# A change to a kernel

A Trainium2 kernel in raw Bass. Each change is traced through the code before it is run; then its result is given, and at the end why.

## The inputs

From the reference program:

~~~python
D_MODEL = 2048
BATCH = 1
SEQ = 256
DEPTH = 1
DEC_BATCH = 8
DEC_SEQ = 8
PAST_LEN = 2048
PAGE_SIZE = 128
N_HEADS = 16
HEAD_DIM = 64
N_KV = 4
GROUP = N_HEADS // N_KV
CMP_LEN = 32
CMP_STRIDE = 16
SEL_BLOCK = 64
SEL_TOP = 16
WINDOW = 512
Q_CHUNK = 64
WIN_QBLK = 128
SSM_WIDTH = D_MODEL // 2
SSM_GROUP = 16
SSM_NGROUPS = SSM_WIDTH // SSM_GROUP
SSM_STATE = 64
D_FF = ((-(-8 * D_MODEL // 3)) + 255) // 256 * 256
Q_COLS = N_HEADS * HEAD_DIM
KV_COLS = N_KV * HEAD_DIM
IN_COLS = Q_COLS + 6 * KV_COLS + 3 * N_HEADS + SSM_WIDTH + 2 * D_MODEL
EPS = 1e-6
NEG = -1e30
FORCE_SCORE = 1e4
kernel_name = 'nsa_s5_gated_hybrid_step'
~~~

The reference program's inputs, by name, type and shape:

~~~text
x_prompt: float32 [1, 256, 2048]
x_sample: float32 [8, 8, 2048]
cache_kv: float32 [1, 160, 128, 4, 4, 64]
state_win: float32 [1, 8, 512, 2, 4, 64]
state_ssm_re: float32 [1, 8, 64, 64]
state_ssm_im: float32 [1, 8, 64, 64]
page_table: int32 [8, 16]
g_mix: float32 [1, 2048]
w_in: float32 [1, 2048, 7728]
w_cmp_pe: float32 [1, 2, 32, 64]
w_cmp_pool: float32 [1, 2, 32]
w_cmp_phi: float32 [1, 2, 64, 64]
w_attn_out: float32 [1, 1024, 2048]
ssm_lam_re: float32 [1, 64, 64]
ssm_lam_im: float32 [1, 64, 64]
ssm_log_dt: float32 [1, 64]
ssm_b_re: float32 [1, 64, 64, 16]
ssm_b_im: float32 [1, 64, 64, 16]
ssm_c_re: float32 [1, 64, 16, 64]
ssm_c_im: float32 [1, 64, 16, 64]
ssm_d: float32 [1, 1024]
w_glu: float32 [1, 1024, 4096]
w_out: float32 [1, 2048, 2048]
g_ffn: float32 [1, 2048]
w_gate: float32 [1, 2048, 5632]
w_up: float32 [1, 2048, 5632]
w_down: float32 [1, 5632, 2048]
g_final: float32 [2048]
~~~

## The kernel

This version passes the check below. Parts that the changes do not touch are left out, as marked.

~~~python
from contextlib import ExitStack, contextmanager
import numpy as np
import concourse.bass as bass
from concourse import mybir
F32 = mybir.dt.float32
F32R = mybir.dt.float32r
I32 = mybir.dt.int32
ALU = mybir.AluOpType
ACT = mybir.ActivationFunctionType
AX_X = mybir.AxisListType.X
P = 128
DM = 2048
SEQ = 256
NB, NQ = 8, 8
NT = SEQ + NB * NQ
KT = DM // P
# ... lines 17 to 20 left out
NG, NS, CH = 64, 64, 16
# ... lines 22 to 27 left out
GH = NG // 2
# ... lines 29 to 75 left out
    at, cols = {}, 0
    for name, a in parts.items():
        at[name] = (cols, cols + a.shape[1])
# ... lines 79 to 92 left out
def build(nc, ins, outs):
# ... lines 94 to 98 left out
    with ExitStack() as ctx:
        def sb(name, shape, dt=F32):
            return ctx.enter_context(nc.sbuf_tensor(name, shape, dt))
        sems, blocks, used = {}, [0], []
        lasting = ("raw_landed", "hi_ready", "split_ready", "tile_full", "bank_free", "stored", "y_stored", "x_spilled", "half_early", "sg_out", "early_")
        def S(name):
            if name not in sems:
                sems[name] = nc.alloc_semaphore(name if name.startswith(lasting) else f"{name}_{blocks[0]}")
            return sems[name]
# ... lines 108 to 114 left out
        PS = [ctx.enter_context(nc.psum_tensor(f"bank{i}", [P, 512], F32)) for i in range(8)]
# ... lines 116 to 129 left out
        rstd = sb("rstd", [P, NT])
# ... lines 131 to 161 left out
        sg_dram = nc.dram_tensor("gate_scratch", [P, 32, NT], F32).ap()
# ... lines 163 to 192 left out
        def multiply(pe, job, i, s, hi, lo, k0=0, each=None, last=None, own=None, sides=None):
# ... lines 194 to 198 left out
            for side in sides:
                bank = PS[0 if job.joined else own if own is not None else s * job.wide + side]
                first = not (job.joined and s)
                final = not (job.joined and not s)
                for k in range(job.kt):
# ... lines 204 to 208 left out
                    at = k * job.width + side * P
# ... lines 210 to 268 left out
        actr = kept.enter_context(nc.sbuf_tensor("actr", [P, 2, KT, NT], F32R))
# ... lines 270 to 273 left out
        with ExitStack() as alias:
            alias.enter_context(nc.sbuf_tensor("w1_place", [P, 6 * KT * P], F32))
            raw3 = [alias.enter_context(nc.sbuf_tensor(f"half_raw{r}", [P, 8 * P], F32)) for r in range(3)]
            state_par = alias.enter_context(nc.sbuf_tensor("state_par", [P, 2560], F32))
        with ExitStack() as alias:
            alias.enter_context(nc.sbuf_tensor("unit_place", [P, 3840], F32))
            unit_in = alias.enter_context(nc.sbuf_tensor("unit_in", [P, 2056], F32))
        phase = ExitStack()
        with ExitStack() as alias:
            half_hi, half_lo = ([alias.enter_context(nc.sbuf_tensor(f"half_{kind}{s}", [P, 8 * P], F32R)) for s in range(2)]
                                for kind in ("hi", "lo"))
        open_weights(phase, "w1")
        open_arena(phase, "arena1")
        take = scratch()
        xrow = take(3 * DM).rearrange("p (t n) -> p t n", t=3)
        gT = take(NT)
        grow = take(P)
        junk = take(1024)
        diag = take(3 * P).rearrange("p (t n) -> p t n", t=3)
        rstdq = take(NT)
        pcol = take(4).rearrange("p (v m) -> p v m", v=2)
        pe32 = take(2 * P).rearrange("p (v d s) -> p v d s", v=2, d=2)
# ... lines 296 to 302 stand in the diff
                self.t0, self.n, self.early = t0, 2 * tiles, early
            def landing(self, n):
                return f"half_early{self.early}{n}" if n < 3 else f"w_landed{n % 3}"
        def half_load(eng, gates, n):
            if n >= 3:
                eng.wait_ge(S("w_split"), n - 2)
            col = C_MG + (gates.t0 + n // 2) * P
            eng.dma_start(raw3[n % 3][:, :].rearrange("p (k c) -> p k c", k=8),
                          w_in[(n % 2) * 1024:(n % 2 + 1) * 1024, col:col + P].rearrange("(k p) c -> p k c", p=P))\
                .then_inc(S(gates.landing(n)), 16)
        par = state_par[:, :]
        Cn = par[:, 0:2048].rearrange("p (r t d s) -> p r t d s", r=2, t=8, d=2)
        dcol = par[:, 2304:2304 + 2 * GH].rearrange("p (h g) -> p h g", h=2)
        par = xT[:, :, :].rearrange("p k n -> p (k n)")
# ... lines 317 to 319 left out
        Bn = par[:, 1024:2048].rearrange("p (r g c) -> p r g c", r=2, g=GH)
        tp = par[:, 2048:2560].rearrange("p (t g) -> p t g", t=16)
        gates = Gates(0, MG_S5, early="_s")
        with program() as block:
# ... lines 324 to 379 left out
            def _(pe):
# ... lines 381 to 399 left out
                for k in range(KT):
                    pe.wait_ge(S("h_ready"), k + 1)
                    for m, (w, x) in enumerate(((w_hi, 0), (w_hi, 1), (w_lo, 0))):
                        mm = pe.matmul(PS[0][:, 0:NT], w[0][:, k * P:(k + 1) * P], actr[:, x, k, :], start=k == 0 and m == 0,
# ... lines 404 to 407 left out
                multiply(pe, job_q[0], 0, 1, actr[:, 0], actr[:, 1])
                pe.wait_ge(S("gcol_copied"), 1)
                multiply(pe, job_q[0], 1, 0, actr[:, 0], actr[:, 1], own=2)
# ... lines 411 to 415 left out
                multiply(pe, job_q[0], 1, 1, actr[:, 0], actr[:, 1], own=3)
                for job in (job_q[1], job_u, job_gt, job_kv):
                    products(pe, job, actr[:, 0], actr[:, 1])
# ... lines 419 to 432 left out
                for a in range(3):
                    tr = nc.tensor.transpose(PS[2][:, a * GH:(a + 1) * GH], lamn[0:GH, a, :], ident[0:GH, 0:GH])
                tr.then_inc(S("lam_full"), 1)
            @block.scalar
            def _(act):
# ... lines 438 to 444 left out
                def turn(ks):
                    for k in ks:
# ... lines 447 to 449 left out
                        nc.scalar.activation(actr[:, 0, k, :], PS[4 + k % 4][:, 0:NT], ACT.Copy, scale=gcol[:, k:k + 1]).then_inc(S("h_hi_ready"), 1)
# ... lines 451 to 475 left out
                for a, lam in enumerate((lam_re, lam_im)):
                    act.dma_start(lamn[0:GH, a, :], lam[0].rearrange("(g h) p -> g (h p)", h=2)).then_inc(S("lam_landed"), 16)
                act.dma_start(ldn[0:GH, :], log_dt[0].rearrange("(g h) -> g h", h=2)).then_inc(S("lam_landed"), 16)
# ... lines 479 to 489 left out
            def _(dve):
# ... lines 491 to 497 left out
                def turn(ks):
                    for k in ks:
# ... lines 500 to 502 left out
                        V.scalar_tensor_tensor(out=actr[:, 1, k, :], in0=PS[4 + k % 4][:, 0:NT], scalar=gcol[:, k:k + 1],
                                               in1=actr[:, 0, k, :].bitcast(F32), op0=ALU.mult, op1=ALU.subtract).then_inc(S("h_ready"), 1)
# ... lines 505 to 521 left out
                V.tensor_copy(rstd[:, :], PS[7][:, 0:NT])
                V.tensor_scalar(rstdq, PS[7][:, 0:NT], SC, None, ALU.mult).then_inc(S("norm_order"), 1)
                dve.wait_ge(S("norm_order"), 3)
                def scale_in(job, dst, t0, by, own=False):
                    def read(i, s):
                        full(dve, job, i, s)
                        V.tensor_tensor(dst[:, bass.ds(i * 2 + (t0 + s), 1), :].rearrange("p a n -> p (a n)"), PS[2 * i + s if own else s][:, 0:NT],
                                        by, ALU.mult).then_inc(S(f"bank_free{s}"), 1)
                    return read
                def u_in(i, s):
                    full(dve, job_u, i, s)
                    V.tensor_tensor(uT[:, bass.ds(i * 2 + s, 1), :].rearrange("p o n -> p (o n)").rearrange("p (s a) -> p a s", s=L),
                                    PS[s][:, 0:NT].rearrange("p (a s) -> p a s", s=L), rstd[:, :].rearrange("p (a s) -> p a s", s=L),
                                    ALU.mult).then_inc(S(f"bank_free{s}"), 1)
                def gate_scale(i, s):
                    if s:
                        full(dve, job_gt, i, s)
                        V.tensor_tensor(gT[0:48, :], PS[0][0:48, 0:NT], rstd[0:48, :], ALU.mult).then_inc(S("bank_free0"), 1)
# ... lines 540 to 542 left out
                kv_scale = scale_in(job_kv, kvT, 0, rstd[:, :])
# ... lines 544 to 558 left out
                V.tensor_copy(lamn[0:GH, 2, :].rearrange("p (h s) -> p h s", h=2),
                              ldn[0:GH, :].unsqueeze(2).broadcast_to([GH, 2, 64])).then_inc(S("ldt_rows"), 1)
# ... lines 561 to 577 left out
                dve.wait_ge(S("first_split"), 2)
        phase.close()
        halves_w = phase.enter_context(ExitStack())
        halves_w.enter_context(nc.sbuf_tensor("halves_place", [P, 4 * 8 * P], F32R))
        mid = halves_w.enter_context(nc.sbuf_tensor("mid", [P, 8192], F32))
        halves_w.enter_context(nc.sbuf_tensor("half_raw_place", [P, 3 * 8 * P], F32))
        sgb = [sq[:, s, :] for s in range(2)]
        def half_round(act, gates, n):
            act.wait_ge(S(gates.landing(n)), 16 * max(n // 3, 1))
            if n >= 2:
                act.wait_ge(S("w_used"), n - 1)
            nc.scalar.copy(half_hi[n % 2][:, :], raw3[n % 3][:, :]).then_inc(S("w_rounded"), 1)
        def half_rest(dve, n):
            dve.wait_ge(S("w_rounded"), n + 1)
# ... lines 592 to 603 stand in the diff
                n = at[0]
                if n == gates.n:
                    return
                at[0] += 1
                pe.wait_ge(S("w_split"), n + 1)
                t, h = n // 2, n % 2
                if h == 0 and t == 1 and gates.t0:
                    pe.wait_ge(S("last_gate_read"), 1)
                if h == 0 and t >= 2:
# ... lines 613 to 619 stand in the diff
        def dense_act(act, gates, done=0):
            at = [0]
            if done:
                act.sem_inc(S("w_rounded"), done)
            else:
                half_round(act, gates, 0)
            def D():
                n = at[0]
                if n == gates.n:
                    return
                at[0] += 1
                if 1 <= n < gates.n - 2:
                    half_load(act, gates, n + 2)
                if done <= n + 1 < gates.n:
                    half_round(act, gates, n + 1)
                if n % 2 == 0 and n >= 2:
                    gate_store(act, gates, n // 2 - 1)
# ... lines 637 to 640 left out
        def dense_dve(dve, gates, done=0):
            at = [0]
            if done:
                dve.sem_inc(S("w_split"), done)
            else:
                half_rest(dve, 0)
            def D():
                n = at[0]
                if n == gates.n:
                    return
                at[0] += 1
                if n % 2 == 0 and n >= 2:
                    gate_out(dve, gates, n // 2 - 1)
                if done <= n + 1 < gates.n:
                    half_rest(dve, n + 1)
            return D
        gates_p = Gates(MG_S5, MG_ALL - MG_S5, early="_p")
        inner = phase.enter_context(ExitStack())
        inner.enter_context(nc.sbuf_tensor("state_par_place", [P, 2560], F32))
        open_arena(inner, "arena2")
        PG = 4
        NPART = GH // PG
        NPAR = GH
# ... lines 664 to 670 left out
        H0 = take_m(2 * NB * GH).rearrange("p (r b g) -> p r b g", r=2, b=NB)
        FinP = take_m(2 * GH).rearrange("p (r g) -> p r g", r=2)
        sc = take_m(3 * 2 * GH).rearrange("p (t r g) -> p t r g", t=3, r=2)
        urows = [take_m(L * PG * 32).rearrange("p (s c) -> p s c", s=L) for _ in range(2)]
        UTa = UTa_flat.rearrange("p (g n) -> p g n", g=GH)
        Bb = take(2 * GH * CH).rearrange("p (r g c) -> p r g c", r=2, g=GH)
        Ct = take(2 * GH * CH).rearrange("p (r g c) -> p r g c", r=2, g=GH)
        PK = take(2 * 9 * GH).rearrange("p (r k g) -> p r k g", r=2, k=9)
        NPI = take(9 * GH).rearrange("p (k g) -> p k g", k=9)
        NPR = take(9 * GH).rearrange("p (k g) -> p k g", k=9)
        RK = take(2 * GH * L).rearrange("p (r g s) -> p r g s", r=2, g=GH)
# ... lines 682 to 684 left out
        take_x = scratch(xT[:, :, :].rearrange("p k n -> p (k n)"), KT * NT)
        ea = take_x(NCH * 2 * GH).rearrange("p (c r g) -> p c r g", c=NCH, r=2)
        Ha = take_x(NCH * 2 * GH).rearrange("p (c r g) -> p c r g", c=NCH, r=2)
        take_ys = scratch(state_par[:, :], 2560)
        stg_fin = take_ys(2 * 3 * P).rearrange("p (r t n) -> p r t n", r=2, t=3)
        EB = [take_ys(256).rearrange("p (r s c) -> p r s c", r=2, s=L) for _ in range(4)]
        stg = [take_ys(256) for _ in range(2)]
        Q.append(state_par[:, 768:768 + 2 * PG * 9 * CH].rearrange("p (r g k c) -> p r g k c", r=2, g=PG, k=9))
        take_o = scratch(oT[:, :, :].rearrange("p k n -> p (k n)"), 8 * NT)
        t1_flat = take_o(PG * 9 * CH)
        t1 = t1_flat.rearrange("p (g k c) -> p g k c", g=PG, k=9)
        FinS = take_o(2 * NB * GH).rearrange("p (r b g) -> p r b g", r=2, b=NB)
        Ga.append(take_o(2 * PG * P).rearrange("p (h g n) -> p h g n", h=2, g=PG))
        dI = take_o(2 * PG * CH).rearrange("p (h g c) -> p h g c", h=2, g=PG)
# ... lines 699 to 704 stand in the diff
            @block.sync
            def _(sp):
                def spread_g(part):
                    sp.wait_ge(S("g_diag"), part + 1)
                    if part >= 2:
                        sp.wait_ge(S("y_full"), 2 * (part - 1))
                    for s in range(L):
                        sp.dma_start(Tt[part % 2][s * CH:(s + 1) * CH, :, :, s * CH:P].rearrange("p h g n -> p (h g) n"),
                                     Ga[part % 2][0:CH, :, :, 0:P - s * CH].rearrange("p h g n -> p (h g) n")).then_inc(S(f"t_landed{part % 2}"), 16)
                sp.wait_ge(S("t_zero"), 2)
                spread_g(0)
                spread_g(1)
                for part in range(NPART):
                    sp.wait_ge(S("y_copied"), 2 * (part + 1))
                    for side in range(2):
                        col = (part * PG + 2 * side) * 32
                        sp.dma_start(y_dram.rearrange("(a s) c -> a s c", s=L)[:, :, col:col + 64],
                                     urows[part % 2][64 * side:64 * side + NCH, :, 0:64]).then_inc(S(f"y_stored{part % 2}"), 16)
                    if part + 2 < NPART:
                        spread_g(part + 2)
                    if part == FIN_AT:
                        for r, (op, os) in enumerate(((sre_prompt, sre_sample), (sim_prompt, sim_sample))):
# ... lines 727 to 730 left out
                            sp.dma_start(op[0, 0].rearrange("(g h) p -> g (h p)", h=2), stg_fin[0:GH, r, 2, :]).then_inc(S("stored"), 16)
                sp.wait_ge(S("x_spilled"), 16)
            @block.gpsimd
            def _(pool):
                G = nc.gpsimd
                G.memset(Ha[:, 0, :, :], 0.0).then_inc(S("h_zero"), 1)
                pool.wait_ge(S("eb_ready"), GH)
# ... lines 738 to 750 left out
            def _(pe):
# ... lines 752 to 771 left out
                        tr = nc.tensor.transpose(bank[:, r * P:(r + 1) * P], EB[m % 4][:, r].rearrange("p s c -> p (s c)"), ident)
                    tr.then_inc(S("turned"), 1)
                def multiply_pair(m):
                    pe.wait_ge(S("e_staged"), m + 1)
                    if m >= 2:
                        pe.wait_ge(S("e_copied"), m - 1)
                    for h in range(2):
                        for r in range(2):
                            mm = pe.matmul(PS[6 + m % 2][h * 64:(h + 1) * 64, r * NCH:(r + 1) * NCH],
                                           stg[m % 2][:, r * P + h * 64:r * P + (h + 1) * 64],
                                           UTa[:, m, h * NCH:(h + 1) * NCH], start=True, stop=True)
                    mm.then_inc(S("e_full"), 1)
                for m in range(2):
                    turn_pair(m)
                for m in range(GH):
# ... lines 787 to 793 stand in the diff
                    for u in range(2):
                        n = 2 * part + u
                        if n >= 2:
                            pe.wait_ge(S("g_copied"), n - 1)
                        for r in range(2):
                            for side in range(2):
                                i = 2 * side + u
                                for h in range(2):
                                    rows, at = slice(h * 64, (h + 1) * 64), 64 * side + 32 * h
                                    mm = pe.matmul(PS[2 + u][at:at + CH, 0:P], Bb[rows, r, part * PG + i, :],
                                                   Q[part % 3][rows, r, i, 0:L, :].rearrange("p k c -> p (k c)"), start=r == 0, stop=r == 1)
                        mm.then_inc(S("g_full"), 1)
                def outputs_of(part):
                    pe.wait_ge(S(f"t_landed{part % 2}"), 128 * (part // 2 + 1))
                    for u in range(2):
# ... lines 809 to 811 left out
                        out = [[PS[4 + 2 * u + h][64 * side:64 * side + NCH, 0:P] for side in range(2)] for h in range(2)]
                        for h in range(2):
                            for side in range(2):
                                i = 2 * side + u
                                pe.matmul(out[h][side], UTa[:, part * PG + i, h * NCH:(h + 1) * NCH], Tt[part % 2][:, h, i, :],
                                          start=True, stop=False)
                        for r in range(2):
                            for side in range(2):
                                i = 2 * side + u
                                for h in range(2):
                                    rows = slice(h * 64, (h + 1) * 64)
                                    mm = pe.matmul(out[h][side], Ha[rows, :, r, part * PG + i],
                                                   Q[part % 3][rows, r, i, 1:L + 1, :].rearrange("p k c -> p (k c)"), start=False, stop=r == 1)
                        mm.then_inc(S("y_full"), 1)
                def turn_final():
                    pe.wait_ge(S("fin_ready"), 1)
                    pe.wait_ge(S("g_copied"), 2 * NPART)
                    for r in range(2):
                        for t in range(2):
                            nc.tensor.transpose(PS[2 + r][:, t * P:(t + 1) * P], FinS[:, r, 4 * t:4 * t + 4, :].rearrange("p b g -> p (b g)"), ident)
                        nc.tensor.transpose(PS[2 + r][0:GH, 256:384], FinP[:, r, :], ident).then_inc(S("fin_full"), 1)
                pe.wait_ge(S("e_copied"), GH)
# ... lines 834 to 848 left out
            def _(act):
# ... lines 850 to 863 left out
                            nc.scalar.copy(Ct[h * 64:(h + 1) * 64, r, b * 16:(b + 1) * 16, :],
                                           PS[4 + 2 * r + b][h * 64:(h + 1) * 64, :].rearrange("p (g h c) -> p g h c", h=2, c=CH)[:, :, h, :])
                act.wait_ge(S("h0_full"), 1)
                nc.scalar.copy(H0.rearrange("p r b g -> p (r b g)"), PS[3][:, :]).then_inc(S("ct_ready"), 1)
                for _ in range(4):
                    D()
                def copy_pair(m):
                    act.wait_ge(S("e_full"), m + 1)
                    nc.scalar.copy(ea[:, :, :, m].rearrange("p c r -> p r c"),
                                   PS[6 + m % 2][:, 0:2 * NCH].rearrange("p (r c) -> p r c", r=2)).then_inc(S("e_copied"), 1)
                for m in range(GH):
                    act.wait_ge(S("turned"), m + 1)
                    if m >= 2:
                        act.wait_ge(S("e_full"), m - 1)
# ... lines 878 to 884 stand in the diff
                def keep_taps(part):
                    if part >= 2:
                        act.wait_ge(S(f"t_landed{part % 2}"), 128 * (part // 2))
                    for u in range(2):
                        act.wait_ge(S("g_full"), 2 * part + u + 1)
                        for side in range(2):
                            for h in range(2):
                                at = 64 * side + 32 * h
                                ins = nc.scalar.copy(Ga[part % 2][0:CH, h, 2 * side + u, :], PS[2 + u][at:at + CH, 0:P])
                        ins.then_inc(S("g_copied"), 1)
                keep_taps(0)
                keep_taps(1)
                for _ in range(SCAN // 2 + 1):
                    D()
                for part in range(NPART):
                    if part >= 2:
                        act.wait_ge(S(f"y_stored{part % 2}"), 32 * (part // 2))
                    for u in range(2):
                        act.wait_ge(S("y_full"), 2 * part + u + 1)
                        for h in range(2):
                            ins = nc.scalar.copy(urows[part % 2][0:64 + NCH, :, u * 32 + h * CH:u * 32 + (h + 1) * CH],
                                                 PS[4 + 2 * u + h][0:64 + NCH, 0:P].rearrange("p (s c) -> p s c", s=L))
                        ins.then_inc(S("y_copied"), 1)
                    for _ in range(PART_D[part] - 1):
                        D()
                    if part + 2 < NPART:
                        keep_taps(part + 2)
                    D()
                for n in range(3):
                    act.wait_ge(S("w_split"), gates.n - 2 + n)
                    half_load(act, gates_p, n)
            @block.vector
            def _(dve):
                V = nc.vector
                order = [0]
                def link(ins):
                    order[0] += 1
                    ins.then_inc(S("s5_order"), 1)
                    dve.wait_ge(S("s5_order"), order[0])
                D = dense_dve(dve, gates, done=2)
                D()
                V.tensor_copy(tp[:, 0:3, :], PS[2][:, 0:96].rearrange("p (a g) -> p a g", a=3)).then_inc(S("lam_ready"), 1)
                dve.wait_ge(S("lam_ready"), 1)
                dve.wait_ge(S("dt_ready"), 1)
                V.tensor_tensor(tp[:, 4, :], tp[:, 0, :], tp[:, 3, :], ALU.mult).then_inc(S("arg_ready"), 1)
                link(V.tensor_tensor(tp[:, 5, :], tp[:, 1, :], tp[:, 3, :], ALU.mult))
                link(V.tensor_scalar(tp[:, 7, :], tp[:, 5, :], float(1 / (2 * np.pi)), MAGIC, ALU.mult, ALU.add))
# ... lines 932 to 957 left out
                for k in (1, 2, 4):
                    a, ks = [pw4[:, t, 0:k, :] for t in range(4)], slice(1, k + 1)
                    top_r, top_i = (PK[:, r, k, :].unsqueeze(1).broadcast_to([P, k, GH]) for r in range(2))
# ... lines 961 to 1010 left out
                            dve.wait_ge(S("y_full"), 2 * (part - 2))
                        V.tensor_tensor(q[:, 0], rows(0), spread(PK[:, 0]), ALU.mult)
                        link(V.tensor_tensor(t1, rows(1), spread(NPI), ALU.mult))
                        link(V.tensor_tensor(q[:, 0], q[:, 0], t1, ALU.add))
                    if 1 in rows_of:
                        V.tensor_tensor(q[:, 1], rows(0), spread(NPI), ALU.mult)
                        link(V.tensor_tensor(t1, rows(1), spread(NPR), ALU.mult))
                        V.tensor_tensor(q[:, 1], q[:, 1], t1, ALU.add).then_inc(S("q_ready"), 1)
                for m in range(3):
                    spread_pair(m)
                    if m:
                        D()
                make_b(slice(8, GH))
                for m in range(GH):
                    if m + 3 < GH:
# ... lines 1026 to 1032 stand in the diff
                a8r = PK[:, 0, L, :].unsqueeze(1).broadcast_to([P, 2, GH])
                link(V.tensor_copy(Ha[:, NPC:NCH, :, :].rearrange("p b r g -> p r b g"), H0))
                def state_step(state, extra, out):
                    V.tensor_tensor(sc[:, 0], a8r, state, ALU.mult)
                    V.tensor_tensor(sc[:, 1, 0, :], NPI[:, L, :], state[:, 1, :], ALU.mult)
                    link(V.tensor_tensor(sc[:, 1, 1, :], PK[:, 1, L, :], state[:, 0, :], ALU.mult))
                    link(V.tensor_tensor(sc[:, 2], sc[:, 0], extra, ALU.add))
                    link(V.tensor_tensor(out, sc[:, 2], sc[:, 1], ALU.add))
                for n in range(SCAN):
                    state_step(Ha[:, n], ea[:, n], Ha[:, n + 1])
                    if n % 2:
                        D()
                dve.sem_inc(S("h_done"), 1)
                D()
                make_q(2)
                def final_states():
# ... lines 1049 to 1051 left out
                    pr, npi, pi = (x[:, L, :].unsqueeze(1).broadcast_to([P, NB, GH]) for x in (PK[:, 0], NPI, PK[:, 1]))
# ... lines 1053 to 1059 left out
                def keep_final():
                    for r in range(2):
                        dve.wait_ge(S("fin_full"), r + 1)
                        V.tensor_copy(stg_fin[:, r, 0:2, :], PS[2 + r][:, 0:256].rearrange("p (t n) -> p t n", t=2))
                        V.tensor_copy(stg_fin[0:GH, r, 2, :], PS[2 + r][0:GH, 256:384]).then_inc(S("fin_copied"), 1)
# ... lines 1065 to 1097 left out
        NW = len(work)
        kv_turns = [(t, c) for t in range(3) for c in (0, 1, 2)]
        gates = gates_p
        QP, RQ = 4, 4
        NQUAD = NPG // QP
        EARLY = 2 * QP
# ... lines 1104 to 1124 left out
        with program() as block:
            @block.sync
            def _(sp):
                sp.dma_start(ptab[0:1, :], page_table.rearrange("b g -> (b g)").rearrange("(o n) -> o n", o=1)).then_inc(S("ptab_landed"), 16)
                sp.wait_ge(S("turned_dve"), 5)
                sp.wait_ge(S("turned_act"), 4)
                for t in range(2):
                    sp.dma_start(kvr_prompt[0, 0, t * P:(t + 1) * P].rearrange("t a g d -> t (a g d)"),
                                 kvp[:, t, 0:1024]).then_inc(S("kv_stored"), 16)
                    sp.dma_start(win_prompt[0, 0, t * P:(t + 1) * P].rearrange("t a g d -> t (a g d)"),
                                 kvp[:, t, 1024:1536]).then_inc(S("kv_stored"), 16)
                sp.dma_start(kvr_sample[0].rearrange("b t a g d -> (b t) (a g d)"), kvp[0:64, 2, 0:1024]).then_inc(S("kv_stored"), 16)
                for b in range(NB):
                    sp.dma_start(win_sample[0, b, WIN - NQ:WIN].rearrange("t a g d -> t (a g d)"),
                                 kvp[b * NQ:(b + 1) * NQ, 2, 1024:1536]).then_inc(S("kv_stored"), 16)
                sp.wait_ge(S("kv_stored"), 13 * 16)
                for m in range(2):
# ... lines 1142 to 1150 stand in the diff
            def _(pool):
                nc.gpsimd.memset(Gp, 0.0).then_inc(S("pads_zero"), 1)
                nc.gpsimd.memset(Vbd, 0.0).then_inc(S("pads_zero"), 1)
                nc.gpsimd.tensor_copy(ks[:, 0:2, :], kvT[:, 4:6, SEQ:NT]).then_inc(S("qs_ready"), 1)
                nc.gpsimd.tensor_copy(ks[:, 2:4, :], kvT[:, 8:10, SEQ:NT]).then_inc(S("qs_ready"), 1)
                for b in range(2):
                    pool.wait_ge(S(f"y_stored{b}"), 32 * (NPART // 2))
                nc.gpsimd.memset(Pc, 0.0).then_inc(S("pads_zero"), 1)
                nc.gpsimd.memset(pw[:, :, 0:31], 0.0)
                nc.gpsimd.memset(pw[:, :, 40:64], 0.0)
                nc.gpsimd.tensor_copy(pw[:, :, 31:32], poolw[:, :, 1, 0:1])
                nc.gpsimd.tensor_copy(pw[:, :, 39:40], poolw[:, :, 0, 7:8])
                nc.gpsimd.tensor_tensor(pw[:, :, 32:39], poolw[:, :, 0, 0:7], poolw[:, :, 1, 1:8], ALU.add)
                for b in range(NB):
                    for g in range(2):
                        nc.gpsimd.tensor_tensor(qst[b][:, g, :].rearrange("p (h n q) -> p h n q", h=2, n=4),
                                                qT[:, 4 * g:4 * g + 4, SEQ + b * NQ:SEQ + (b + 1) * NQ].unsqueeze(1).broadcast_to([P, 2, 4, NQ]),
                                                C("half").unsqueeze(2).unsqueeze(3).broadcast_to([P, 2, 4, NQ]), ALU.mult).then_inc(S("queries_staged"), 1)
                pool.wait_ge(S("queries_staged"), 2 * NB)
                pool.wait_ge(S("kv_stored"), 13 * 16)
                pool.wait_ge(S("w_used"), gates.n)
                nc.gpsimd.tensor_copy(u_q, qT[:, :, 0:P]).then_inc(S("unit_staged"), 1)
                for br in range(2):
                    nc.gpsimd.tensor_copy(u_k[br], kvT[:, 4 + 4 * br:6 + 4 * br, 0:P]).then_inc(S("unit_staged"), 1)
                pool.wait_ge(S("unit_staged"), 3)
# ... lines 1176 to 1182 stand in the diff
                        nc.scalar.copy(kvp[0:TOK[t], t, c * 512:(c + 1) * 512], PS[4 + n % 4][0:TOK[t], :]).then_inc(S("turned_act"), 1)
                for b in range(2):
                    act.wait_ge(S(f"y_stored{b}"), 32 * (NPART // 2))
                D = dense_act(act, gates)
                D()
                D()
                act.wait_ge(S("pads_zero"), 3)
                act.wait_ge(S("ppool_ready"), 1)
                nc.scalar.activation(Gp[:, :, 0:NC_P], pl[:, :, 0:NC_P], ACT.Gelu_apprx_tanh).then_inc(S("pgelu_ready"), 1)
                D()
                for qt in range(2):
                    act.wait_ge(S("pc_shifted"), qt + 1)
                    nc.scalar.activation(Sc, Sc, ACT.Exp).then_inc(S("pc_exp"), 1)
                    D()
                    if qt == 0:
                        D()
                    act.wait_ge(S("pct_full"), qt + 1)
                    nc.scalar.copy(PcT, PS[7][:, :]).then_inc(S("pct_copied"), 1)
                    D()
                D()
                for n in range(NW + 1):
                    if n < NW:
                        KE = P * (work[n][0] + 1)
                        for h in range(4):
                            if h % 2 == 0:
                                act.wait_ge(S("pmax_ready"), 2 * n + h // 2 + 1)
# ... lines 1209 to 1215 stand in the diff
                        if m == 0:
                            act.wait_ge(S("stored"), 6 * 16)
                        if m >= 2:
                            act.wait_ge(S("o_full"), m - 1)
                        for kb in range(work[m][0] + 1):
                            ins = nc.scalar.copy(PTs[m % 2][:, kb].rearrange("p h q -> p (h q)"), PS[4 + kb][:, :])
                        ins.then_inc(S("pt_copied"), 1)
                end_act(act, gates)
            @block.tensor
            def _(pe):
                for n, (t, c) in enumerate(kv_turns):
                    if n >= 4:
                        pe.wait_ge(S(("turned_dve", "turned_act")[n % 2]), n // 2 - 1)
                    for j in range(4):
# ... lines 1230 to 1268 left out
                                       Vbd[:, g].rearrange("p n d -> p (n d)"), start=True, stop=True)
                    mm.then_inc(S("pco_full"), 1)
                D()
                pe.wait_ge(S("pco_done"), 2)
                for n in range(NW + 2):
                    if n < NW:
                        qt, br, c, s = work[n]
                        KE = P * (qt + 1)
                        if n:
                            pe.wait_ge(S("s_read"), 2 * n)
                        for j in range(2):
                            for pair in range(2):
                                a = pair * 64
                                mm = pe.matmul(PS[2 + pair][:, j * 256:j * 256 + KE],
                                               qT[a:a + 64, 4 * c + 2 * s + j, qt * P:(qt + 1) * P],
# ... lines 1284 to 1289 stand in the diff
                        qt = work[m][0]
                        pe.wait_ge(S("p_ready"), m + 1)
                        if m:
                            pe.wait_ge(S("pt_copied"), m)
                        for kb in range(qt + 1):
                            for h in range(4):
                                tr = nc.tensor.transpose(PS[4 + kb][:, h * P:(h + 1) * P], Sb[m % 2][:, h, kb * P:(kb + 1) * P], ident)
                        tr.then_inc(S("pt_full"), 1)
                    if n >= 2:
                        m = n - 2
                        qt, br, c, s = work[m]
                        pe.wait_ge(S("pt_copied"), m + 1)
                        if m >= 2:
                            pe.wait_ge(S("o_done"), m - 1)
                        for h in range(4):
                            g = 2 * c + h // 2
                            for kb in range(qt + 1):
                                mm = pe.matmul(PS[6 + m % 2][:, h * 64:(h + 1) * 64], PTs[m % 2][:, kb, h, :],
                                               kvp[:, kb, (768 if br == 0 else 1280) + g * 64:(768 if br == 0 else 1280) + (g + 1) * 64],
                                               start=kb == 0, stop=kb == qt)
                        mm.then_inc(S("o_full"), 1)
                pe.wait_ge(S("o_done"), NW)
                for c in range(2):
                    for j in range(4):
                        tr = nc.tensor.transpose(PS[2 + c][:, j * P:(j + 1) * P],
                                                 oacc[1][:, 2 * (4 * c + j):2 * (4 * c + j) + 2, :].rearrange("p h d -> p (h d)"), ident)
                    tr.then_inc(S("ot_full"), 1)
# ... lines 1317 to 1324 stand in the diff
                    ins.then_inc(S("p_order"), 1)
                    dve.wait_ge(S("p_order"), order[0])
                for n, (t, c) in enumerate(kv_turns):
                    if n % 2 == 0:
                        dve.wait_ge(S("turn_full"), n + 1)
                        V.tensor_copy(kvp[0:TOK[t], t, c * 512:(c + 1) * 512], PS[4 + n % 4][0:TOK[t], :]).then_inc(S("turned_dve"), 1)
                for b in range(2):
                    dve.wait_ge(S(f"y_stored{b}"), 32 * (NPART // 2))
                D = dense_dve(dve, gates)
                dve.wait_ge(S("ppool_full"), 1)
                parts = PS[6][:, 0:P].rearrange("p (a m c) -> p a m c", a=4, m=2)
                for v in range(2):
                    V.tensor_scalar(pl[:, 2 * v:2 * v + 2, 0:NC_P], parts[:, 2 * v:2 * v + 2, 0, 0:NC_P], pec[:, v:v + 1], None, ALU.add).then_inc(S("p_order"), 1)
                order[0] += 2
# ... lines 1339 to 1378 left out
                D()
                dve.wait_ge(S("pco_done"), 2)
                for n in range(NW + 2):
                    if n < NW:
                        qt, br, c, s = work[n]
                        KE = P * (qt + 1)
                        if n >= 2:
                            dve.wait_ge(S("pt_full"), n - 1)
                        for pair in range(2):
                            dve.wait_ge(S("s_full"), 2 * n + pair + 1)
                            for h in (2 * pair, 2 * pair + 1):
                                ins = V.scalar_tensor_tensor(out=Sb[n % 2][:, h, 0:KE], in0=C("distp")[:, SEQ - KE:SEQ], scalar=-slope(4 * (2 * c + pair) + 2 * s + h % 2),
                                                             in1=PS[2 + pair][:, (h % 2) * 256:(h % 2) * 256 + KE], op0=ALU.mult, op1=ALU.add)
                            ins.then_inc(S("s_read"), 1)
# ... lines 1393 to 1398 stand in the diff
                        qt, br, c, s = work[m]
                        dve.wait_ge(S("o_full"), m + 1)
                        dve.wait_ge(S("p_ready"), m + 1)
                        link(V.reciprocal(rs[:, m, :], rs[:, m, :]))
                        gains = gN[:, qt, (br + 1) * NH + 8 * c:(br + 1) * NH + 8 * c + 8].rearrange("p (g n) -> p g n", g=2)[:, :, 2 * s:2 * s + 2]
                        link(V.tensor_tensor(wgt[:, m, :].rearrange("p (g n) -> p g n", g=2), rs[:, m, :].rearrange("p (g n) -> p g n", g=2), gains, ALU.mult))
                        link(V.tensor_tensor(ot[m % 2], PS[6 + m % 2][:, 0:256].rearrange("p (h d) -> p h d", h=4),
                                             wgt[:, m, :].unsqueeze(2).broadcast_to([P, 4, 64]), ALU.mult))
                        held_o = oacc[qt][:, 8 * c:8 * c + 8, :].rearrange("p (g n) d -> p g n d", g=2)[:, :, 2 * s:2 * s + 2, :]
                        V.tensor_tensor(held_o, held_o, ot[m % 2].rearrange("p (g n) d -> p g n d", g=2), ALU.add).then_inc(S("o_done"), 1)
                gate_out(dve, gates, gates.n // 2 - 1)
                for c in range(2):
                    dve.wait_ge(S("ot_full"), c + 1)
                    V.tensor_copy(oT[:, 4 * c:4 * c + 4, P:2 * P], PS[2 + c][:, :].rearrange("p (j q) -> p j q", j=4)).then_inc(S("ot_ready"), 1)
# ... lines 1413 to 1438 left out
        def held(at):
            return first_quads[at] if at < EARLY // QP else quad[at % RQ]
# ... lines 1441 to 1464 left out
        u_o = rstd[:, 0:256].rearrange("p (h d) -> p h d", h=4)
# ... lines 1466 to 1469 left out
        actr = phase.enter_context(nc.sbuf_tensor("act2", [P, 2, KT, NT], F32R))
# ... lines 1471 to 1483 left out
        hi, lo = actr[:, 0], actr[:, 1]
        REST = 1536
        EIGHT = 8 * NT
        y_hi, y_lo = actr[:, 0, 0:8], actr[:, 0, 8:16]
# ... lines 1488 to 1496 left out
        def page_wait(eng, n):
            loads = n // RP + (n % RP >= EARLY)
# ... lines 1499 to 1526 left out
        with program() as block:
            @block.sync
            def _(sp):
# ... lines 1530 to 1547 left out
                for q in range(EARLY // QP, RQ):
# ... lines 1549 to 1592 left out
            def _(pool):
# ... lines 1594 to 1601 left out
                def gates(dst, at, name):
                    pool.dma_start(dst, sg_dram[:, at:at + 4, :]).then_inc(S(name), 16)
                for s in range(2):
                    pool.wait_ge(S(f"sg_out{s}"), 16 * (MG_ALL // 2))
# ... lines 1606 to 1970 left out
            def _(act):
# ... lines 1972 to 2134 left out
                def round_m(t):
                    act.wait_ge(S("m_ready"), KT + t + 1)
                    A.copy(actr[:, 0, t, :], xT[:, t, :]).then_inc(S("m_rounded"), 1)
# ... lines 2138 to 2194 left out
                def silu(c):
                    def read(i, s):
                        n = FK * c + i
                        if s == 0 and n == 0:
                            act.wait_ge(S("mean_ready"), 1)
                            A.activation(rstd[:, :], rstd[:, :], ACT.Sqrt).then_inc(S("root_ready"), 1)
# ... lines 2201 to 2205 left out
                        else:
                            act.wait_ge(S("hid_ready2"), n + 1)
                            A.copy(actr[:, 0, i, :], tmp).then_inc(S("hid_rounded"), 1)
# ... lines 2209 to 2235 left out
            def _(dve):
# ... lines 2237 to 2436 left out
                def rest_m(t):
                    dve.wait_ge(S("m_rounded"), t + 1)
                    V.tensor_tensor(actr[:, 1, t, :], xT[:, t, :], actr[:, 0, t, :].bitcast(F32), ALU.subtract).then_inc(S("m_split"), 1)
                def during_ao(i, s):
# ... lines 2441 to 2444 left out
                    for side, part in enumerate((tmp, tg)):
                        ins = V.tensor_tensor(part, PS[2 * s + side][:, 0:NT], ga[:, t + side, :], ALU.mult)
                    ins.then_inc(S(f"bank_free{s}"), 1)
                    dve.wait_ge(S(f"bank_free{s}"), job_ao.base + i + 2)
                    for side, part in enumerate((tmp, tg)):
                        V.tensor_tensor(xT[:, t + side, :], xT[:, t + side, :], part, ALU.add).then_inc(S("m_ready"), 1)
# ... lines 2451 to 2466 left out
                def gated(c):
                    def read(i, s):
                        n = FK * c + i
                        if s == 0 and n == 0:
                            dve.wait_ge(S("ss_full"), 1)
                            V.tensor_scalar(rstd[:, :], PS[7][:, 0:NT], 1.0 / DM, EPS, ALU.mult, ALU.add).then_inc(S("mean_ready"), 1)
                            dve.wait_ge(S("root_ready"), 1)
                            link(V.reciprocal(rstd[:, :], rstd[:, :]))
                        full(dve, job_ffn[c], i, s)
                        if s == 0:
                            if n:
                                dve.wait_ge(S("silu_ready"), n)
                            V.tensor_tensor(tg, PS[0][:, 0:NT], rstd[:, :], ALU.mult).then_inc(S("bank_free0"), 1)
                            dve.wait_ge(S("bank_free0"), job_ffn[c].base + i + 2)
                            dve.sem_inc(S("gate_scaled"), 1)
                        else:
                            if n:
                                dve.wait_ge(S("hid_ready"), n)
                            V.tensor_tensor(tmp, PS[1][:, 0:NT], rstd[:, :], ALU.mult).then_inc(S("bank_free1"), 1)
# ... lines 2486 to 2489 left out
                            V.tensor_tensor(actr[:, 1, i, :], tmp, actr[:, 0, i, :].bitcast(F32), ALU.subtract).then_inc(S("hid_ready"), 1)
# ... lines 2491 to 2538 left out
~~~

## The check

Each version is built for the chip and then run in the instruction-level simulator with its race detector on. The run must end, and the outputs must be finite and agree with the reference within bounds. A version can fail by a data race, a semaphore race, a deadlock, NaN or inf, wrong values, a read of memory that it has not written, or a refusal by the build. The simulator fills memory that was never written with NaN and refuses most reads of bytes that still belong to an earlier tile.

## Change 1, to the kernel above

~~~diff
--- before.py
+++ after.py
@@ -296,7 +296,7 @@
         pl32 = take(2)
         TOK = [P, P, NT - 2 * P]
         HALF = DM // 2
-        MG_S5 = 24
+        MG_S5 = 23
         MG_ALL = 32
         class Gates:
             def __init__(self, t0, tiles, early=""):
@@ -592,12 +592,14 @@
             nc.vector.tensor_tensor(half_lo[n % 2][:, :], raw3[n % 3][:, :], half_hi[n % 2][:, :].bitcast(F32), ALU.subtract).then_inc(S("w_split"), 1)
         def gate_out(dve, gates, t):
             dve.wait_ge(S("w_used"), 2 * t + 2)
-            if gates.t0 + t >= 2:
-                dve.wait_ge(S(f"sg_out{t % 2}"), 16 * ((gates.t0 + t) // 2))
-            nc.vector.tensor_tensor(sgb[t % 2], PS[t % 2][:, 0:NT], rstd[:, :], ALU.mult).then_inc(S("gate_read"), 1)
+            at = gates.t0 + t
+            if at >= 2:
+                dve.wait_ge(S(f"sg_out{at % 2}"), 16 * (at // 2))
+            nc.vector.tensor_tensor(sgb[at % 2], PS[at % 2][:, 0:NT], rstd[:, :], ALU.mult).then_inc(S("gate_read"), 1)
         def gate_store(act, gates, t):
+            at = gates.t0 + t
             act.wait_ge(S("gate_read"), t + 1)
-            act.dma_start(sg_dram[:, gates.t0 + t, :], sgb[t % 2]).then_inc(S(f"sg_out{t % 2}"), 16)
+            act.dma_start(sg_dram[:, at, :], sgb[at % 2]).then_inc(S(f"sg_out{at % 2}"), 16)
         def dense_pe(pe, gates):
             at = [0]
             def D():
@@ -613,7 +615,7 @@
                     pe.wait_ge(S("gate_read"), t - 1)
                 for k in range(8):
                     for m, (w, x) in enumerate(((half_hi, 0), (half_hi, 1), (half_lo, 0))):
-                        mm = pe.matmul(PS[t % 2][:, 0:NT], w[h][:, k * P:(k + 1) * P], actr[:, x, 8 * h + k, :],
+                        mm = pe.matmul(PS[(gates.t0 + t) % 2][:, 0:NT], w[h][:, k * P:(k + 1) * P], actr[:, x, 8 * h + k, :],
                                        start=h == 0 and k == 0 and m == 0, stop=h == 1 and k == 7 and m == 2)
                 mm.then_inc(S("w_used"), 1)
             return D
@@ -699,6 +701,7 @@
         tb = QT_flat[:, 0:1024].rearrange("p (t g c) -> p t g c", t=2, g=GH)
         pw4 = QT_flat[:, 1024:1536].rearrange("p (t k g) -> p t k g", t=4, k=4)
         SCAN = NPC - 1
+        SCAN_D = range(1, GH - 4, 2)
         PART_D = (2, 2, 1, 1, 1, 1, 1, 1)
         FIN_AT = NPART - 2
         with program() as block:
@@ -787,7 +790,7 @@
                     if m + 2 < GH:
                         turn_pair(m + 2)
                     multiply_pair(m)
-                    if m % 2:
+                    if m in SCAN_D:
                         D()
                 def taps(part):
                     pe.wait_ge(S("q_ready"), part + 1)
@@ -878,7 +881,7 @@
                     nc.scalar.copy(stg[m % 2], PS[4 + m % 2][:, 0:256]).then_inc(S("e_staged"), 1)
                     if m >= 2:
                         copy_pair(m - 2)
-                    if m % 2:
+                    if m in SCAN_D:
                         D()
                 for m in (GH - 2, GH - 1):
                     copy_pair(m)
@@ -1026,7 +1029,7 @@
                         spread_pair(m + 3)
                     if m in (10, 14, 18, 22):
                         make_q((m - 10) // 8, rows_of=((m - 10) // 4 % 2,))
-                    if m % 2:
+                    if m in SCAN_D:
                         D()
                 dve.wait_ge(S("e_copied"), GH)
                 dve.wait_ge(S("h_zero"), 1)
@@ -1142,9 +1145,11 @@
                     load_recent_keys(sp, m, f"early_recent{m}")
                     load_new(sp, m, f"early_recent{m}")
                 sp.wait_ge(S("ptab_landed"), 16)
-                sp.wait_ge(S("w_used"), gates.n)
-                for n in range(EARLY):
+                sp.wait_ge(S("w_used"), gates.n - 1)
+                for n in (1, 2, 4, 5, 0, 3, 6, 7):
                     q, j = n // QP, n % QP
+                    if n == 0:
+                        sp.wait_ge(S("w_used"), gates.n)
                     load_page(sp, early[:, ((1 - q) * QP + j) * 1024:((1 - q) * QP + j + 1) * 1024], n, f"early_quad{q}")
                 sp.dma_start(early[:, 8192:10240], kbias[:, 0:PAST]).then_inc(S("early_bias"), 16)
             @block.gpsimd
@@ -1176,7 +1181,8 @@
             @block.scalar
             def _(act):
                 act.wait_ge(S("last_gate_read"), 1)
-                act.dma_start(sg_dram[:, MG_S5 - 1, :], sgb[1]).then_inc(S("sg_out1"), 16)
+                side = (MG_S5 - 1) % 2
+                act.dma_start(sg_dram[:, MG_S5 - 1, :], sgb[side]).then_inc(S(f"sg_out{side}"), 16)
                 for n, (t, c) in enumerate(kv_turns):
                     if n % 2:
                         act.wait_ge(S("turn_full"), n + 1)
@@ -1209,7 +1215,7 @@
                             ins = nc.scalar.activation(Sb[n % 2][:, h, 0:KE], Sb[n % 2][:, h, 0:KE], ACT.Exp,
                                                        bias=nmx[:, n, h:h + 1], accum_out=rs[:, n, h:h + 1])
                         ins.then_inc(S("p_ready"), 1)
-                        D()
+                    D()
                     if n >= 1:
                         m = n - 1
                         act.wait_ge(S("pt_full"), m + 1)
@@ -1284,6 +1290,7 @@
                                                kvT[a:a + 64, 4 + 4 * br + c, 0:KE], start=True, stop=True)
                                 if j:
                                     mm.then_inc(S("s_full"), 1)
+                    if n <= NW:
                         D()
                     if 1 <= n <= NW:
                         m = n - 1
@@ -1317,8 +1324,9 @@
             @block.vector
             def _(dve):
                 V = nc.vector
-                dve.wait_ge(S("sg_out1"), 16 * ((MG_S5 - 1) // 2))
-                V.tensor_tensor(sgb[1], PS[1][:, 0:NT], rstd[:, :], ALU.mult).then_inc(S("last_gate_read"), 1)
+                side = (MG_S5 - 1) % 2
+                dve.wait_ge(S(f"sg_out{side}"), 16 * ((MG_S5 - 1) // 2))
+                V.tensor_tensor(sgb[side], PS[side][:, 0:NT], rstd[:, :], ALU.mult).then_inc(S("last_gate_read"), 1)
                 order = [0]
                 def link(ins):
                     order[0] += 1
@@ -1393,6 +1401,7 @@
                             dve.wait_ge(S("s_read"), 2 * n + pair + 1)
                             V.tensor_reduce(nmx[:, n, 2 * pair:2 * pair + 2], Sb[n % 2][:, 2 * pair:2 * pair + 2, 0:KE], AX_X, ALU.max, negate=True)\
                                 .then_inc(S("pmax_ready"), 1)
+                    if n <= NW:
                         D()
                     if n >= 2:
                         m = n - 2
~~~

### Trace

1. The hunks in order.
- `MG_S5` goes from 24 to 23: `gates.n` 48 to 46, `gates_p` starts at tile 23 with n 16 to 18.
- `gate_out` and `gate_store` pick `sgb`, `PS[0/1]` and `sg_out` by the global tile `at`.
- The `dense_pe` bank becomes `(t0 + t) % 2`.
- `SCAN_D = range(1, 28, 2)` gives 14 `D()` calls instead of 16 in the pair loop, on PE, ACT and DVE.
- SP: pages 1, 2, 4, 5 load into `early` after `w_used >= n - 1`, the rest after `w_used >= n`.
- ACT stores tile 22 from `sgb[0]` on `sg_out0`.
- ACT `D()` runs for every n in 0..NW; PE and DVE `D()` run for n <= NW.
- DVE reads the last S5 gate from `PS[0]` into `sgb[0]`.

2. Do the `D()` calls in the S5 block cover 46 halves?
- ACT, printed: 4 + 14 + (`SCAN // 2 + 1`) + sum(`PART_D`).
- L = 8 (128 = 8·16), so NPC = 32, SCAN = 31, giving 16. `PART_D` sums to 10, so the total is 44.
- The old total on the same lines was 46 against 48. Two more calls stand in lines left out, and both sides fall by 2.
- The closing waits `w_split >= gates.n - 2 + n` are 44, 45, 46. `half_rest(n+1)` brings `w_split` to 46 at call n = 44, which is enough.
- All three engines drop the same two calls (m = 29, 31), so the D index at every later point shifts equally.

3. Is `raw3` rotation right with n = 46?
- Half h uses `raw3[h % 3]`. The last halves 43, 44, 45 use slots 1, 2, 0.
- The early loads for `gates_p`: n = 0 writes `raw3[0]` after `w_split >= 44`, n = 1 writes `raw3[1]` after 45, n = 2 writes `raw3[2]` after 46.
- With 48 halves, `gates.n - 2 + n` = 46, 47, 48 meant halves 45, 46, 47 were split, on slots 0, 1, 2. That matched exactly.
- With 46, `w_split >= 44` means halves 0..43 are split. Slot 0 was last read by half 42 but is still due for half 45.

4. When does ACT reach that loop?
- It comes after all of ACT's `D()` calls. Half 45 was loaded at n = 43 (`1 <= 43 < 44`, `half_load(45)` into `raw3[0]`) and rounded at n = 44 after its landing wait, with an increment on `w_rounded`.
- DVE `half_rest(45)` reads `raw3[45 % 3 = 0]` after `w_rounded >= 46` and brings `w_split` to 46.
- ACT's early load n = 0: `act.wait_ge(S("w_split"), gates.n - 2 + n)` is 44, then `half_load(act, gates_p, 0)` writes `raw3[0]`. For n < 3 `half_load` has no wait of its own.
- So the DMA write of `raw3[0]` is ordered only after `half_rest(43)`, not after `half_rest(45)` which reads it.

5. Does another ACT wait imply `w_split >= 46`?
- `half_round(45)` waits `w_used >= 44`, which follows PE's wait `w_split >= 44`. That is not enough.
- ACT's last `D()` is n = 45. It loads nothing (45 is not below 44) and rounds nothing (46 is not below 46). n is odd, so there is no `gate_store`. It has no wait.
- ACT call n = 44 does `gate_store(21)`, waiting `gate_read >= 22`. In DVE's `D()` at n = 44, `gate_out(21)` is issued first and `half_rest(45)` second, so the increment comes before the read of `raw3[0]`.
- In the part loop each of parts 2..7 has one `D()` at its end. Call 45 follows part 7 and call 44 follows part 6. In part 7 ACT waits `y_stored1` and `y_full >= 15, 16`.
- PE `outputs_of(7)` could follow PE's `D()` n = 45, which waits `w_split >= 46`. The PE order stands in lines 834 to 848, left out.
- If PE mirrors ACT, PE calls n = 44 (waiting `w_split >= 45`) before `outputs_of(7)` and n = 45 after it. Then `y_full >= 16` implies only `w_split >= 45`, half 44 on slot 2.
- `outputs_of(7)` also needs `t_landed1`, through `g_diag`, and `q_ready` for part 7 from DVE. For `g_diag` part 7, SP issues `spread_g(7)` during part 5. DVE emits `q_ready` for part 7 before its call n = 44. The DVE order is in lines left out.
- No printed line orders the load after `half_rest(45)`. The printed wait is two counts short for slot 0.

6. The other two early loads.
- n = 1 writes slot 1, last read by half 43. It needs 44 and waits 45, so it is safe.
- n = 2 writes slot 2, last read by half 44. It needs 45 and waits 46, also safe.
- There is a second conflict on slot 0: ACT's own `half_round(45)` reads `raw3[0]`. The wait for 44 does not cover its completion either, unless a later chain through PE or DVE does.

7. `sg_out` counts.
- `gate_out` at tile `at` waits `16 * (at // 2)` on its own parity, which counts all earlier tiles of that parity.
- Tile 22 waits `sg_out0 >= 176`: tiles 0..20 even are 11 stores. In the S5 block the last `gate_store` is n = 44, tile 21, so all 11 are issued.
- Tile 23 waits `sg_out1 >= 176` (tiles 1..21), and tile 24 waits 192, which includes the store of tile 22.
- The totals are 16 even and 16 odd, matching `16 * (MG_ALL // 2)`.

8. Banks in the prompt block.
- Tile 22 sits in `PS[0]`. `gates_p` t = 0 is tile 23 in `PS[1]`, whose last content, tile 21, was read in the previous block.
- t = 1 is tile 24 in `PS[0]`, guarded by `pe.wait_ge(S("last_gate_read"), 1)`. For t >= 2, `gate_read >= t - 1` frees the bank of t - 2.

9. `D()` count in the prompt block.
- ACT has 2 + 1 + 3 + 2 + 1 = 9 calls before the loop, and previously NW in it. The earlier need of 16 against NW = 8 or so leaves one spare; `work` is left out.
- The change adds one call per engine, giving 18 if NW = 8, which equals the new n.
- At n = NW, PE waits `w_split`, which DVE supplied one call earlier. No cycle shows in the printed lines.

10. The early pages after `w_used >= 17`.
- Pages 1, 2, 4, 5 land at columns 5120, 6144, 0 and 1024 of `early`. Half 17 still reads `actr[:, 0:2, 8:16]` and `half_hi/lo[1]`.
- If `early` aliases `actr` (5120 floats per x), the live ranges are 2560..5120 and 7680..10240. The four early pages (0..2048 and 5120..7168) avoid both. The definition of `early` is left out.

11. Weighing.
- Counts, banks and `sg_out` values close.
- The rotation of `raw3` depended on `gates.n` being a multiple of 3, and 46 is not. The early DMA into `raw3[0]` waits for `w_split >= 44` while `half_rest(45)` still reads that slot.
- This is met at the end of the S5 block, before any prompt-block change. The forecast is a data race on `raw3[0]`, unless a left-out PE or DVE ordering happens to cover it.

Verdict before the run: it fails with a data race (chance of passing: 13 in 100).

### Result

The version failed with a data race.

~~~text
RaceCondition: Single-core race (core 0)
WRITE(half_raw0) without proper synchronization with prior op READ(half_raw0) which is DVE instruction #582, but this WRITE is only synchronized with DVE instructions through #581. The current op is SDMA packets on HWDGE queue of Activation (qActDynamicHW) engines 0,1,2,3,4,5,6,7,8,9,10,11,12,13,14,15 (#75 on engine 0).
Prior Instruction I-4871 : DVE TensorTensor wait:S[w_rounded_1]>=46 out=[dt.float32r@half_lo1_set:[[1024, 128], [1, 1024]]] in=[dt.float32@half_raw0_set:[[1024, 128], [1, 1024]], dt.float32@half_hi1_set:[[1024, 128], [1, 1024]]] op=AluOpType.subtract  update:S[w_split_1]++1
Current Instruction I-4034 : ACT DMACopy wait:S[w_split_1]>=44 out=[dt.float32@half_raw0_set:[[1024, 128], [128, 8], [1, 128]]] in=[dt.float32@in_w_in_dram_set+6576:[[7728, 128], [989184, 8], [1, 128]]] queue=qActDynamicHW mode=Copy oob_is_err=True cce_op=AluOpType.bypass single_packet=False ant_dge_precooked=True  update:S[half_early_p0]+=16
~~~

## Trying a fix

Step 4 found it: DVE #582 is `half_rest(45)` reading `half_raw0`, held for `w_rounded_1` >= 46, while the ACT load waits only `w_split_1` >= 44. `MG_S5 = 23` set it off. The repair must wait for all `gates.n` splits; the loading loop owns that wait.

~~~diff
--- before.py
+++ after.py
@@ -914,6 +914,6 @@
                         keep_taps(part + 2)
                     D()
+                act.wait_ge(S("w_split"), gates.n)
                 for n in range(3):
-                    act.wait_ge(S("w_split"), gates.n - 2 + n)
                     half_load(act, gates_p, n)
             @block.vector
~~~

The 46th `w_split` increment belongs to `half_rest(45)`, which itself waits for ACT's `half_round(45)`, so all three slots are free for any remainder of `gates.n`. DVE posts it in `D()` call 44 without needing anything from ACT after its last call, so no deadlock is expected. The prompt block has not yet been reached: the eighteenth `D()` call, the bank parity and the early pages rest partly on left-out lines and remain the main risk. Chance of passing: 80 in 100.

The patched version passed the check.

The run confirms that waiting for all `gates.n` splits cures the fault; the patched version was not run on a chip. Load 0 alone needs all `gates.n` splits: loads 1 and 2 need 44 and 45. They stand behind load 0 in ACT's order, so its wait holds them too. The forecast's "eighteenth `D()` call" guesses at left-out lines. The run tested no hunk of the change alone.

## Why change 1 failed

For n < 3 `half_load` has no wait of its own, so the ACT loop that calls it must keep the rule: the load into slot n must follow the split of the last half in that slot. With `gates.n` = 48 the old counts fitted slot by slot.

A chip is exposed too (not run). The Trainium skill, "Trainium Architecture — The Big Picture", calls unsynchronized concurrent access to the same memory a real hazard. A DMA landing early would corrupt `half_lo1` and gate tile 22.

The trace in hindsight. Steps 3 to 5 decided it. One clause of step 4 is false: the load is not ordered "only after `half_rest(43)`". The message has it synchronized through DVE #581, the instruction just before `half_rest(45)`, so it follows `half_rest(44)` as well; the `gate_read >= 22` wait of step 5 gives that order.

The message settles the doubt of step 5: no left-out PE or DVE ordering covers the read. The second conflict of step 6, `half_round(45)` reading `raw3[0]`, is not reported; the patched version is free of it, because `w_split >= 46` follows `w_rounded >= 46`.

Steps 2 (NPC = 32, two unseen calls), 9 (NW = 8) and 10 (`early` aliasing `actr`) rested on left-out lines. The patched version keeps those hunks and ran without deadlock or race in the simulator.

To carry over. When a change alters the trip count of a loop that rotates buffers by `n % k`, recompute which trip last uses each slot. Then check every later wait that hands those slots to a new writer, including waits on lines the diff does not touch.
